# A change to a kernel

A Trainium2 kernel in raw Bass. Each change is traced through the code before it is run; then its result is given, and at the end why.

## The inputs

From the reference program:

~~~python
D_MODEL = 2048
BATCH = 1
SEQ = 256
DEPTH = 1
HG_HEADS = 8
HG_KDIM = 128
HG_VDIM = 128
HG_QF = HG_HEADS * HG_KDIM
HG_WIDTH = HG_HEADS * HG_VDIM
HG_CHUNK = 64
AT_HEADS = 16
AT_KV_HEADS = 2
AT_HEAD_DIM = 64
AT_GROUP = AT_HEADS // AT_KV_HEADS
AT_WIDTH = AT_HEADS * AT_HEAD_DIM
AT_KV_WIDTH = AT_KV_HEADS * AT_HEAD_DIM
WINDOW = 128
BLOCK = 128
D_FF = 4 * D_MODEL
EPS = 1e-6
SPLIT_SIZES = (HG_QF, HG_QF, HG_WIDTH, HG_WIDTH, AT_WIDTH, AT_KV_WIDTH, AT_KV_WIDTH, D_MODEL, D_MODEL)
D_IN = sum(SPLIT_SIZES)
N_DIFF_HEADS = 8
DIFF_QK_DIM = 64
DIFF_V_DIM = 2 * DIFF_QK_DIM
N_DSA_HEADS = 8
DSA_HEAD_DIM = 128
N_IDX_HEADS = 16
IDX_DIM = 64
INDEX_TOPK = 256
D_FF_2 = ((8 * D_MODEL // 3 + 255) // 256) * 256
ROPE_THETA = 500000.0
ROPE_FRACTION = 4
Q_BLOCK = 128
ADA_CHUNKS = 6
RMS_EPS = 1e-6
DIFF_Q = N_DIFF_HEADS * 2 * DIFF_QK_DIM
DIFF_K = N_DIFF_HEADS * 2 * DIFF_QK_DIM
DIFF_V = N_DIFF_HEADS * DIFF_V_DIM
DSA_Q = N_DSA_HEADS * DSA_HEAD_DIM
IDX_K = IDX_DIM
def setup_inputs(seed=0):
    out = dict(first_inputs(seed))
    for name, value in second_inputs(seed + 1).items():
        if name != "x":
            out[name + "_2"] = value
    return out
def setup_inputs(seed=0):
    import zlib
    import numpy as np
    out = dict(_drawn_inputs(seed))
    spreads = {}
    factors = {'q_norm': 3.48,
     'k_norm': 3.366,
     'sinks': 6.792,
     'g_attn_pre_2': 3.259,
     'g_attn_post_2': 4.676,
     'g_ffn_pre_2': 3.479,
     'g_ffn_post_2': 4.841,
     'lambda_q1_2': 64.0,
     'lambda_k1_2': 200.0,
     'lambda_q2_2': 4.103,
     'g_diff_sub_2': 5.543}
    for name, (base, spread) in spreads.items():
        noise = np.random.default_rng([zlib.crc32(name.encode()), seed]).standard_normal(out[name].shape)
        drawn = base * np.exp(spread * noise) if base else spread * noise
        out[name] = __import__('jax').numpy.asarray(drawn.astype(out[name].dtype))
    for name, factor in factors.items():
        out[name] = (out[name] * factor).astype(out[name].dtype)
    return out
~~~

## The kernel

This version passes the check below. Parts that the changes do not touch are left out, as marked.

~~~python
from contextlib import ExitStack
import numpy as np
import concourse.bass as bass
from concourse import mybir
F32 = mybir.dt.float32
F32R = mybir.dt.float32r
I32 = mybir.dt.int32
ACT = mybir.ActivationFunctionType
ALU = mybir.AluOpType
AX = mybir.AxisListType
P = 128
T = 256
D = 2048
ND = D // P
EPS = 1e-6
NEG = -1e30
TAKEN = -3e38
TOPK = 64
SC = 3 * P
QT = (slice(0, P), slice(P, SC))
# ... lines 21 to 23 left out
C_NMIX, C_NFFN, C_GAPRE, C_GAPOST, C_GFPRE, C_GFPOST, C_C, C_LB, C_HG, C_GD, C_QN, C_KN = (
# ... lines 25 to 30 left out
        self.panel = before.panel + sum(before.steps) if before else 0
        self.step = before.step + len(before.steps) if before else 0
        self.steps = steps
L1 = Layer(None, [4] * 11)
LGY = Layer(L1, [4, 2] * 8)
L4 = Layer(LGY, [4] * 4)
LF1 = Layer(L4, [4] * 32)
L7 = Layer(LF1, [4] * 11)
L8 = Layer(L7, [4] * 4)
LF2 = Layer(L8, ([4] * 12) * 2 + [4] * 6 + [3] * 4)
# ... lines 41 to 46 stand in the diff
N_SMALL = 10
def build(nc, x, norm_mix, w_in, lb_logits, hg_norm, q_norm, k_norm, sinks, w_hg_out, w_at_out,
          w_out, norm_ffn, w_up, w_down, c_2, positions_2, w_ada_2, b_ada_2, g_attn_pre_2,
# ... lines 50 to 52 left out
    xt_spill = nc.dram_tensor("xt_spill", (P, ND * T), F32, kind="Internal").ap()
    ctx = ExitStack()
    with ctx:
# ... lines 56 to 64 left out
        ada_acc = at("ada_acc", [P, 1024], F32, 120)
# ... lines 66 to 94 left out
        ada_ring1 = [ada_w[:, 0, :], ada_w[:, 1, :], ada_more1[:, 0, :], ada_more1[:, 1, :]]
        ada_ring2 = [ada_w[:, 0, :], ada_w[:, 1, :], ada_more2[:, 0, :], ada_more2[:, 1, :]]
        bada = cols[:, NCOL:NCOL + 96]
        csil = sm_cols[:, 0:16]
# ... lines 99 to 112 left out
        gf = sm_cols[:, 112:128]
# ... lines 114 to 145 left out
        ps = ctx.enter_context(nc.psum_tensor("ps", [P, 8, 512], F32))
        sems = {}
        def sem(name):
            if name not in sems:
                sems[name] = ctx.enter_context(nc.semaphore(name))
            return sems[name]
        raw_loaded = [sem(f"raw_loaded{i}") for i in range(RAW_SLOTS)]
# ... lines 153 to 159 stand in the diff
            v = w[0].rearrange("(k p) n -> p k n", p=P)
            return v[:, k0:k0 + (kt or v.shape[1]), :]
        win, win2 = kview(w_in), kview(w_in_2)
        G_HG, G_AT = 5376, 5376 + D
        @block.sync
        def _(sp):
            slots = raw[:].rearrange("p s (k n) -> p s k n", k=KT_PANEL)
            def load(p, slot, parts):
                sp.wait_ge(wl_ready, 2 * p + 2)
                for n, (c0, width, src) in enumerate(parts):
                    inc = 16 if n < len(parts) - 1 else PANEL_INC - 16 * n
# ... lines 171 to 176 stand in the diff
            with sp.Fori(0, 5) as i:
                for s in range(2):
                    for k in range(4):
                        load(8 * i + 4 * s + k, k, [(0, 512, win[:, 4 * k:4 * k + 4, bass.ds(1024 * i + 512 * s, 512)])])
# ... lines 181 to 189 stand in the diff
                              (256, 256, ks(win, k)[:, :, bass.ds(n0 + G_AT, 256)])])
                    for k in range(2):
                        load(LGY.panel + 24 * i + 6 * s + 4 + k, (6 * s + 4 + k) % 4,
                             [(0, 256, ks(whg, k)[:, :, bass.ds(4 * i + s, 1), :].rearrange("p k c n -> p k (c n)")),
                              (256, 256, ks(wat, k)[:, :, bass.ds(4 * i + s, 1), :].rearrange("p k c n -> p k (c n)"))])
            sp.wait_ge(sem("swa_out_lo"), 8)
            sp.dma_start(xt[:].rearrange("p j t -> p (j t)"), xt_spill).then_inc(sem("xt_reloaded"), 16)
            def plain(lay, w, steps):
                with sp.Fori(0, steps // 2) as i:
                    for s in range(2):
                        for k in range(4):
# ... lines 201 to 206 stand in the diff
                for s in range(4):
# ... lines 208 to 229 stand in the diff
                             [(0, 512, wd2[:, bass.ds(16 * c + 4 * k, 4), 512 * s:512 * s + 512])])
            tail = LF2.panel + 96
            for s in range(6):
                for k in range(4):
                    load(tail + 4 * s + k, k, [(0, 256, ks(wg, k)[:, :, 4096 + 256 * s:4352 + 256 * s]),
                                               (256, 256, ks(wu, k)[:, :, 4096 + 256 * s:4352 + 256 * s])])
            for s in range(4):
                for k in range(3):
                    load(tail + 24 + 3 * s + k, (3 * s + k) % 4,
                         [(0, 512, wd2[:, 32 + 4 * k:36 + 4 * k, 512 * s:512 * s + 512])])
            out_v = out[0].rearrange("(t p) d -> p t d", p=P)
            for q in range(4):
                sp.wait_ge(sem("out_rows"), 2 * q + 2)
                sp.dma_start(out_v[:, :, 512 * q:512 * q + 512], xout[:, :, 512 * q:512 * q + 512]
                             ).then_inc(sem("out_stored"), 16)
            sp.wait_ge(sem("out_stored"), 64)
# ... lines 246 to 254 left out
        NORM_FFN, NORM_A, NORM_MIXED, NORM_F, NORM_FF = range(5)
# ... lines 256 to 259 left out
        FILL_MIX, FILL_MIXED, FILL_FFN, FILL_A, FILL_ATT, FILL_F = range(6)
# ... lines 261 to 272 left out
        def vsems(name):
            return {s: sem(f"{name}_{s}") for s in (
                "scored", "masked", "peaked", "maxed", "expd", "weighted", "turned", "pt_ready", "mixed",
                "out_hi", "out_lo")}
        SWA = dict(groups=4, sm=smw1, pt=pt1, outs=4, tiles=2, free="out_lo", steps=9, s=vsems("swa"),
# ... lines 278 to 282 left out
        DIFF = dict(groups=4, sm=smw2, pt=pt2, outs=2, tiles=2, free="out_hi", steps=8, s=vsems("diff"),
# ... lines 284 to 288 left out
        DSA = dict(groups=2, sm=smw2, pt=pt2, outs=4, tiles=4, free="out_hi", steps=8, s=vsems("dsa"),
                   q=lambda g, m, qt: z[:, Z_SQ + 4 * g + m, qt * P:(qt + 1) * P],
                   k=lambda g, m: z[:, Z_SK, :],
                   v=lambda g, o, kt: vts[:, kt, :],
                   src=lambda o: o,
# ... lines 294 to 335 stand in the diff
                last = len(tiles) - 1
                for h in range(2 * panels):
                    slot = (2 * p + h) % WH_SLOTS
                    if split is not None:
                        pe.wait_ge(split[0], split[1] + 2 * h + 2)
                    pe.wait_ge(wl_ready, 2 * (p + dp) + h + 9)
                    for n, (c0, m) in enumerate(tiles):
                        b = bank(t, n)
                        for kk in range(2):
                            k = 2 * h + kk
                            end = k == 4 * panels - 1
                            x2 = rhs(n, k)
                            w0 = 512 * kk + c0
                            nc.tensor.matmul(ps[0:m, b, :], wh[:, slot, w0:w0 + m], x2, start=k == 0, stop=False)
                            mm = nc.tensor.matmul(ps[0:m, b, 0:T], wl[:, slot, w0:w0 + m], x2[:, 0:T],
                                                  start=False, stop=end)
# ... lines 352 to 358 stand in the diff
            def ada_sums(chunk, t, dt):
                pe.wait_ge(tile_summed, 4 * (t + dt) + 4)
                pe.wait_ge(ada_used, 16 * chunk + 20)
                for j in range(8):
                    mm = nc.tensor.matmul(ps[:, bank(t, 0), j:j + 1], ada_acc[:, j * P:(j + 1) * P], ones[:, 0:1],
                                          start=True, stop=True)
                mm.then_inc(ada_summed, 1)
            FULL = [(0, P), (P, P), (2 * P, P), (3 * P, P)]
            def from_hs(n, k):
# ... lines 368 to 370 left out
            def norm_sums(k, t):
                if k in AT_ONCE:
                    for j in range(4):
# ... lines 374 to 377 left out
                        mm.then_inc(sem("squares_read"), 1)
                else:
                    pe.wait_ge(tile_summed, 4 * t + 4)
# ... lines 381 to 388 left out
            def pair_sums(ns, b):
                for n in ns:
                    _, kind, row, _ = pair_norms[n]
# ... lines 392 to 474 left out
            pe.wait_ge(sem("hs_lo"), 8)
            for s in range(2):
                if s:
                    pe.wait_ge(sem("hs_lo"), ND)
                step(4 * s, 0, s, 0, FULL, from_hs, split=(sem("hs_lo"), 0) if s == 0 else None)
# ... lines 480 to 533 left out
            pe.wait_ge(tile_summed, 4 * LGY.step + 8)
# ... lines 535 to 555 left out
            attention(SWA)
            pe.wait_ge(SWA["s"]["out_lo"], 8)
            def from_heads(n, k):
                return (ohg if n < 2 else oat)[:, k, :]
# ... lines 560 to 572 stand in the diff
            def ffn_chunk(c, first=False):
                for s in range(4):
# ... lines 575 to 596 stand in the diff
                                 start=True, stop=True).then_inc(sem("rope_turned"), 1)
            def rope_turns(s):
                pe.wait_ge(tile_summed, 4 * (L7.step + s + 1) + 4)
                for j, r in enumerate(ropes_of(s)):
                    rope_turn(r, bank(L7.step + s + 1, 1 + j))
            for s in ROPE_STEPS:
# ... lines 603 to 611 stand in the diff
            for r in range(15, 18):
                pe.wait_ge(sem("rope_sin"), 15 if r < 17 else 16)
# ... lines 614 to 647 left out
            with pe.Fori(0, 2) as i:
                for s in range(2):
                    step(L8.panel + 4 * s, 8 * i, L8.step + s, 2 * i, FULL, from_hs,
                         split=(sem("hs_lo"), ND * FILL_ATT) if s == 0 else None)
            norm_sums(NORM_MIXED, LF2.step)
            pe.wait_ge(sem("rooted"), NORM_MIXED + 1)
            norm_sums(NORM_F, LF2.step)
            ff2_lo = sem("ff2_lo")
            with pe.Fori(0, 2) as c:
                for s in range(8):
                    step(LF2.panel + 4 * s, 48 * c, LF2.step + s, 12 * c, FULL, from_hs,
# ... lines 659 to 665 stand in the diff
                step(LF2.panel + 120 + 3 * s, 0, LF2.step + 30 + s, 0, FULL, from_ff, panels=3,
                     split=(ff2_lo, 32) if s == 0 else None)
# ... lines 668 to 676 left out
        def _(act):
            def feed(h, dp):
                if h >= N_HALVES:
                    return
                slot, q = (h // 2) % RAW_SLOTS, h % 2
                if q == 0:
                    act.wait_ge(raw_loaded[slot], PANEL_INC * (h // 8 + 1) + PANEL_INC // 4 * dp)
                act.wait_ge(half_used, h + 2 * dp + 1)
                nc.scalar.activation(wh[:, h % WH_SLOTS, :], raw[:, slot, HALF * q:HALF * (q + 1)], ACT.Copy
                                     ).then_inc(wh_ready, 1)
            def copy_halves(t, dt, p_end, dp, widths=(P, P, P, P)):
                last = len(widths) - 1
                for n, m in enumerate(widths):
                    if n < last:
                        act.wait_ge(tile_done, 3 * (t + dt) + n + 1)
                    else:
                        act.wait_ge(half_used, 2 * (p_end + dp) + 4)
                    act.wait_ge(tile_summed, 4 * (t + dt) + n + 5)
                    nc.scalar.activation(te[0:m, n, :], ps[0:m, bank(t, n), T:2 * T], ACT.Copy
                                         ).then_inc(half_copied, 1 if n < 3 and n < last else 4 - n)
            def square(k, j, ready, n):
                src, first, _, _ = norms[k]
                act.wait_ge(ready, n)
                if j >= 2:
                    if k in AT_ONCE:
                        act.wait_ge(sem("squares_read"), 4 * AT_ONCE.index(k) + j - 1)
# ... lines 703 to 707 left out
            def norm_root(k, t):
                if k in AT_ONCE:
                    act.wait_ge(sem("squares_read"), 4 * AT_ONCE.index(k) + 4)
                else:
                    act.wait_ge(sem("norm_summed"), AHEAD.index(k) + 1)
                nc.scalar.activation(rstd[:, 0, :], ps[:, bank(t, 0), 0:T], ACT.Sqrt, bias=eps, scale=1.0 / D
                                     ).then_inc(sem("rooted"), 1)
            def gain(k, j):
                if k not in RESIDUAL:
                    return
                src, first, col, _ = norms[k]
# ... lines 719 to 783 left out
                    for t in range(v["tiles"]):
# ... lines 785 to 836 left out
            def setup_funcs():
                act.wait_ge(sem("setup_values"), 1)
                nc.scalar.activation(csil, cols[:, C_C:C_C + ND], ACT.Silu).then_inc(sem("setup_funcs"), 1)
                nc.scalar.activation(lbc, lbc, ACT.Exp).then_inc(sem("setup_funcs"), 1)
                nc.scalar.activation(lame, lamd, ACT.Exp).then_inc(sem("setup_funcs"), 1)
# ... lines 842 to 856 left out
            def two_steps(lay, i):
                for s in range(2):
                    p, t = lay.panel + 4 * s, lay.step + s
                    for h in range(8):
                        feed(2 * p + h + 4, 8 * i)
                    copy_halves(t, 2 * i, p + 4, 8 * i)
# ... lines 863 to 923 left out
            def gates_and_outputs(s, i):
                p, t = LGY.panel + 6 * s, LGY.step + 2 * s
                for h in range(8):
                    feed(2 * p + h + 4, 12 * i)
                copy_halves(t, 4 * i, p + 4, 12 * i)
                for n in range(4):
                    act.wait_ge(tile_summed, 4 * (t + 4 * i) + n + 9)
                    nc.scalar.activation(gt[:, n, :], ts[:, n, :], ACT.Sigmoid).then_inc(sem("gate_ready"), 1)
                for h in range(4):
                    feed(2 * p + 12 + h, 12 * i)
                    if s == 7:
                        mixed_high(MIXED_EARLY[h])
                copy_halves(t + 1, 4 * i, p + 6, 12 * i)
# ... lines 937 to 971 left out
            last_steps(LF1.panel + 96 + 16, LF1.step + 28, NORM_A, sem("xt_updated"), 64)
            norm_root(NORM_A, L7.step)
            hs_high(FILL_A, shift=norms[NORM_A][3])
            with act.Fori(0, 3) as i:
                two_steps(L7, i)
            for s in ROPE_STEPS:
                for h in range(8):
                    feed(2 * (L7.panel + 4 * s) + h + 4, 0)
# ... lines 980 to 986 stand in the diff
                nc.scalar.activation(vtd[:, :, 2 * b:2 * b + 2, :],
                                     ps[:, 2 + b, :].rearrange("p (k h c) -> p k h c", k=2, h=2), ACT.Copy
# ... lines 989 to 1015 left out
            def gated(p, dp, t, dt, u):
                for h in range(8):
                    feed(2 * p + h + 4, dp)
                copy_halves(t, dt, p + 4, dp)
                for n in range(2):
                    act.wait_ge(tile_summed, 4 * (t + dt) + n + 9)
                    nc.scalar.activation(gt[:, n, :], ts[:, n, :], ACT.Silu).then_inc(sem("silu_ready"), 1)
                for n in range(2):
                    act.wait_ge(sem("ff2_value"), u[0] + u[1] + n + 1)
                    nc.scalar.activation(ff[:, u[2] + n, 0:T], ts[:, 2 + n, :], ACT.Copy).then_inc(sem("ff2_hi"), 1)
# ... lines 1026 to 1043 left out
        def _(dve):
# ... lines 1045 to 1050 left out
            def feed(h, dp):
                if h >= N_HALVES:
                    return
                slot, q = (h // 2) % RAW_SLOTS, h % 2
                dve.wait_ge(wh_ready, h + 2 * dp + 1)
                nc.vector.tensor_tensor(wl[:, h % WH_SLOTS, :], raw[:, slot, HALF * q:HALF * (q + 1)],
                                        wh[:, h % WH_SLOTS, :], ALU.subtract).then_inc(wl_ready, 1)
# ... lines 1058 to 1074 left out
                                                   op0=ALU.mult, op1=ALU.subtract).then_inc(sem("hs_lo"), 1)
# ... lines 1076 to 1087 left out
                dve.wait_ge(sem("rooted"), k + 1)
# ... lines 1089 to 1092 left out
                                        ).then_inc(sem("hs_lo"), 1)
            def norm_fill(k, fill):
                src, first, gain, _ = norms[k]
# ... lines 1096 to 1099 left out
                            dve.wait_ge(sem("hs_lo"), ND * fill + j - 3)
# ... lines 1101 to 1105 left out
            def norm_residual(k):
                src, first, _, _ = norms[k]
# ... lines 1108 to 1123 left out
            def pair_scale(ns, banks):
                for i, n in enumerate(ns):
                    t0, _, _, gain = pair_norms[n]
# ... lines 1127 to 1131 left out
            def attention(v, low=None, between=None, first=None):
                s, sm, outs = v["s"], v["sm"], v["outs"]
                def mask_and_max(g):
# ... lines 1135 to 1137 left out
                    for m in range(4):
                        dve.wait_ge(s["scored"], 4 * g + m + 1)
                        dst = sm[:, b, m, :]
                        if v is SWA:
                            slope = float(np.float32(2.0) ** np.float32(-8.0 * (4 * g + m + 1) / 16))
                            ins = nc.vector.scalar_tensor_tensor(out=dst, in0=mask[:], scalar=-slope, in1=ps[:, m, 0:SC],
                                                                 op0=ALU.mult, op1=ALU.add)
                        else:
                            scale, add = (0.125, mask) if v is DIFF else (float(P) ** -0.5, selm)
                            ins = nc.vector.scalar_tensor_tensor(out=dst, in0=ps[:, m, 0:SC], scalar=scale, in1=add[:],
# ... lines 1148 to 1150 left out
                    for qt in range(2):
                        ins = nc.vector.tensor_reduce(mx[:, b, :].rearrange("p (m a) -> p m a", a=2)[:, :, qt],
# ... lines 1153 to 1192 left out
                    for t in range(v["tiles"]):
                        i = v["tiles"] * g + t
# ... lines 1195 to 1233 left out
                                               op0=ALU.mult, op1=ALU.subtract).then_inc(sem("hs_lo"), 1)
# ... lines 1235 to 1244 left out
                dve.wait_ge(sem("setup_funcs"), 3)
# ... lines 1246 to 1273 left out
            def to_z(i, s, t):
                for n in range(4):
                    total(t, 2 * i, n, z[:, 8 * i + 4 * s + n, :])
# ... lines 1277 to 1286 left out
            def two_steps(lay, i, finish):
                for s in range(2):
                    p, t = lay.panel + 4 * s, lay.step + s
                    for h in range(8):
                        feed(2 * p + h + 4, 8 * i)
                    finish(i, s, t)
# ... lines 1293 to 1348 left out
            for i in range(10):
# ... lines 1350 to 1359 left out
                if 1 <= i <= 8:
                    h = i - 1
                    dve.wait_ge(sem("hg_kv"), 2 * h + 2)
                    for c in range(3):
                        kv = ps[:, 4 + h % 2, c * P:(c + 1) * P]
                        if c == 0:
                            ins = nc.vector.tensor_copy(st[:, h % 2, 0, :], kv)
                        else:
                            dve.wait_ge(sem("hg_state"), 3 * h + c)
                            ins = nc.vector.scalar_tensor_tensor(
                                out=st[:, h % 2, c, :], in0=st[:, h % 2, c - 1, :],
                                scalar=dl[:, h % 4, c:c + 1], in1=kv, op0=ALU.mult, op1=ALU.add)
                        ins.then_inc(sem("hg_state"), 1)
# ... lines 1373 to 1380 left out
            for j in range(4):
                o = z[:, Z_HI + 2 * j:Z_HI + 2 * j + 2, :]
                dve.wait_ge(sem("pair_normed"), j + 6)
                nc.vector.tensor_tensor(o, o, z[:, Z_HG + 2 * j:Z_HG + 2 * j + 2, :], ALU.mult
                                        ).then_inc(sem("hg_gated"), 1)
            for h in range(8):
                dve.wait_ge(sem("ohg_hi"), h + 1)
# ... lines 1388 to 1393 stand in the diff
                                        bada[:, bass.ds(8 * chunk, 8)], ALU.add).then_inc(ada_read, 1)
            def gates_and_outputs(s, i):
# ... lines 1396 to 1403 stand in the diff
                    if s == 7 and h >= 8:
                        mixed_low(MIXED_EARLY[h - 8])
                dve.wait_ge(sem("gate_ready"), 8 * i + 4 * s + 4)
                for n in range(4):
                    total(t + 1, 4 * i, n, ts[:, n, :])
                for n in range(4):
                    summed(t + 1, 4 * i, n)
                    nc.vector.tensor_tensor(ts[:, n, :], ts[:, n, :], gt[:, n, :], ALU.mult
                                            ).then_inc(sem("gated"), 1)
                for n in range(2):
                    dve.wait_ge(sem("gated"), 8 * i + 4 * s + n + 3)
                    nc.vector.tensor_tensor(z[:, 4 * i + 2 * s + n + Z_MIX, :], ts[:, n, :], ts[:, 2 + n, :],
                                            ALU.add).then_inc(sem("mixture"), 1)
            def mixed_low(tiles):
                for j in tiles:
                    dve.wait_ge(sem("hs_hi"), ND * FILL_MIXED + j + 1)
                    nc.vector.tensor_tensor(hs[:, j, T:2 * T], z[:, Z_MIX + j, :], hs[:, j, 0:T], ALU.subtract
                                            ).then_inc(sem("hs_lo"), 1)
# ... lines 1422 to 1428 left out
            def to_x(i, s, t):
                for n in range(4):
                    total(t, 2 * i, n, ts[:, n, :])
                for n in range(4):
                    summed(t, 2 * i, n)
                    x1 = xt[:, 8 * i + 4 * s + n, :]
                    nc.vector.tensor_tensor(x1, x1, ts[:, n, :], ALU.add).then_inc(sem("xt_updated"), 1)
            last_steps(L4.panel, NORM_FFN, lambda s: to_x(0, s, L4.step + s))
            def ffn_steps(c, steps, first=False):
                for s in steps:
# ... lines 1439 to 1446 stand in the diff
                            fold(NORM_A, s - 5)
                    for n in range(4):
                        total(t, 8 * c, n, ts[:, n, :])
                    if s < 4:
                        u = 4 * s
                        for n in range(4):
                            summed(t, 8 * c, n)
                            nc.vector.tensor_tensor(ts[:, n, :], ts[:, n, :], rstd[:, 0, :], ALU.mult
# ... lines 1455 to 1464 left out
                    else:
                        for n in range(4):
                            summed(t, 8 * c, n)
                            x1 = xt[:, 4 * (s - 4) + n, :]
                            nc.vector.tensor_tensor(x1, x1, ts[:, n, :], ALU.add).then_inc(sem("xt_updated"), 1)
            ffn_steps(0, range(8), first=True)
            with dve.Fori(1, 3) as c:
                ffn_steps(c, range(8))
            ffn_steps(3, range(8))
            def modulate(dst, m0, c0, one):
                link(nc.vector.scalar_tensor_tensor(out=dst, in0=mod[:, m0:m0 + ND], scalar=one,
                                                    in1=cols[:, c0:c0 + ND], op0=ALU.add, op1=ALU.mult))
# ... lines 1477 to 1484 stand in the diff
                if r >= 2:
                    dve.wait_ge(sem("rope_done"), r - 1)
                nc.vector.tensor_tensor(ts[:, 2 * (r % 2):2 * (r % 2) + n, :],
                                        ps[:, b, 0:n * T].rearrange("p (a t) -> p a t", a=n),
                                        trig[:, w, 1, :].unsqueeze(1).to_broadcast([P, n, T]), ALU.mult
# ... lines 1490 to 1493 left out
            def rope_add(r):
                t0, n, _ = ropes[r]
                dve.wait_ge(sem("rope_cos"), r + 1)
                nc.vector.tensor_tensor(z[:, t0:t0 + n, :], z[:, t0:t0 + n, :], ts[:, 2 * (r % 2):2 * (r % 2) + n, :],
                                        ALU.add).then_inc(sem("rope_done"), 1)
            for s in ROPE_STEPS:
# ... lines 1500 to 1507 stand in the diff
                        rope_add(ropes_of(s)[h - 5])
                for n in range(4 if s < 10 else 3):
# ... lines 1510 to 1513 left out
                if r > 15:
                    rope_add(r - 1)
# ... lines 1516 to 1523 stand in the diff
            for i in range(16):
                dve.wait_ge(sem("idx_relu"), i + 1)
                for qt in range(2):
                    if i:
                        dve.wait_ge(sem("idx_added"), 2 * i + qt - 1)
                    nc.vector.scalar_tensor_tensor(out=sc[:, QT[qt]], in0=rl[:, i % 4, QT[qt]],
                                                   scalar=iw[:, qt, i:i + 1], in1=sc[:, QT[qt]],
                                                   op0=ALU.mult, op1=ALU.add).then_inc(sem("idx_added"), 1)
            dve.wait_ge(sem("idx_added"), 32)
            picked = sem("picked")
            def pick(g):
                n = 8 * g
                for _ in range(TOPK // 8 // 4):
                    for find in (True, False):
                        for qt in range(2):
                            if n >= 2:
                                dve.wait_ge(picked, n - 1)
                            if find:
                                ins = nc.vector.max(m8[:, qt, :], sc[:, QT[qt]])
                            else:
                                ins = nc.vector.match_replace(sc[:, QT[qt]], m8[:, qt, :], sc[:, QT[qt]], TAKEN)
                            ins.then_inc(picked, 1)
# ... lines 1546 to 1557 left out
            for j in range(ND):
                dve.wait_ge(sem("hs_hi"), ND * FILL_ATT + j + 1)
                nc.vector.tensor_tensor(hs[:, j, T:2 * T], z[:, Z_DV + j, :], hs[:, j, 0:T], ALU.subtract
                                        ).then_inc(sem("hs_lo"), 1)
            last_steps(L8.panel, NORM_MIXED, lambda s: to_z(0, s, L8.step + s))
# ... lines 1563 to 1571 stand in the diff
                    dve.wait_ge(sem("silu_ready"), u[0] + u[1] + n + 1)
                    summed(t, dt, 2 + n)
                    nc.vector.tensor_tensor(ts[:, 2 + n, :], ts[:, 2 + n, :], gt[:, n, :], ALU.mult
                                            ).then_inc(sem("ff2_value"), 1)
                for n in range(2):
                    dve.wait_ge(sem("ff2_hi"), u[0] + u[1] + n + 1)
                    nc.vector.tensor_tensor(ff[:, u[2] + n, T:2 * T], ts[:, 2 + n, :], ff[:, u[2] + n, 0:T],
                                            ALU.subtract).then_inc(sem("ff2_lo"), 1)
            def accumulate(t, dt, s):
                for n in range(4):
                    total(t, dt, n, ts[:, n, :])
                for n in range(4):
                    summed(t, dt, n)
                    y = z[:, Z_FF2 + 4 * s + n, :]
                    nc.vector.tensor_tensor(y, y, ts[:, n, :], ALU.add).then_inc(sem("ff_added"), 1)
            with dve.Fori(0, 2) as c:
# ... lines 1588 to 1598 stand in the diff
            dve.wait_ge(sem("ff_added"), 48)
            norm_residual(NORM_FF)
# ... lines 1601 to 1649 left out
~~~

## The check

Each version is built for the chip and then run in the instruction-level simulator with its race detector on. The run must end, and the outputs must be finite and agree with the reference within bounds. A version can fail by a data race, a semaphore race, a deadlock, NaN or inf, wrong values, a read of memory that it has not written, or a refusal by the build. The simulator fills memory that was never written with NaN and refuses most reads of bytes that still belong to an earlier tile. The race detector takes semaphore waits and drains, with what follows from them, as order. Queue order serves between TensorE's matmuls and transposes, except in the row-tile case below; on another engine it does not order a compute instruction's write after an earlier compute instruction's read, whatever the distance. It also counts as data races, when nothing orders them, two engines on one PSUM bank and 32-partition quadrant, reads included; two matmuls from different row tiles of one tiling mode into one bank and quadrant; and two Pool instructions in which different Q7 cores both read or both write the same 16 partitions, the cores being counted from each operand's start partition. A wait on an engine's compute instruction covers its earlier compute instructions. Most reads of SBUF or PSUM bytes last written under another tensor's name are refused, padding included.

## Change 1, to the kernel above

~~~diff
--- before.py
+++ after.py
@@ -41,6 +41,7 @@
 N_PANELS = LF2.panel + sum(LF2.steps)
 N_HALVES = 2 * N_PANELS
 WH_SLOTS = 4
+ADA_HALVES = [{0: 0, 2: 1, 5: 2, 7: 3}, {0: 4, 2: 5, 5: 6, 7: 7}, {0: 8, 2: 9, 5: 10, 7: 11}, {0: 12, 1: 13, 2: 14, 3: 15}]
 RAW_SLOTS = 4
 PANEL_INC = 64
 N_VECTORS = 15
@@ -153,7 +154,7 @@
         wh_ready, wl_ready, half_used = sem("wh_ready"), sem("wl_ready"), sem("half_used")
         tile_done, half_copied, tile_summed = sem("tile_done"), sem("half_copied"), sem("tile_summed")
         ada_loaded = [sem(f"ada_loaded{i}") for i in range(4)]
-        ada_scaled, ada_used, ada_summed, ada_read = sem("ada_scaled"), sem("ada_used"), sem("ada_summed"), sem("ada_read")
+        ada_used, ada_summed, ada_read = sem("ada_used"), sem("ada_summed"), sem("ada_read")
         vectors_loaded, small_loaded, x_loaded = sem("vectors_loaded"), sem("small_loaded"), [sem("x_loaded0"), sem("x_loaded1")]
         block = ctx.enter_context(nc.Block())
         def kview(w, k0=0, kt=None):
@@ -171,6 +172,10 @@
                     sp.dma_start(slots[:, slot, :, c0:c0 + width], src).then_inc(raw_loaded[slot], inc)
             def ks(v, k):
                 return v[:, KT_PANEL * k:KT_PANEL * (k + 1)]
+            def ada_load(chunk, k, ring):
+                sp.wait_ge(ada_used, 16 * chunk + k + 1)
+                sp.dma_start(ring[k % 4], w_ada_2[0, k * P:(k + 1) * P, bass.ds(1024 * chunk, 1024)]
+                             ).then_inc(ada_loaded[k % 4], 16)
             for t in range(2):
                 sp.dma_start(xin[:, t, :], x[0, t * P:(t + 1) * P, :]).then_inc(x_loaded[t], 16)
             sp.wait_ge(vectors_loaded, 16 * N_VECTORS)
@@ -181,9 +186,14 @@
             for k in range(4):
                 load(40 + k, k, [(0, 256, ks(win, k)[:, :, 5120:5376])])
             whg, wat = (kview(w).rearrange("p k (c n) -> p k c n", n=256) for w in (w_hg_out, w_at_out))
-            with sp.Fori(0, 2) as i:
+            for i in range(2):
                 for s in range(4):
                     n0 = 1024 * i + 256 * s
+                    if i:
+                        if s == 0:
+                            sp.wait_ge(sem("swa_out_lo"), 8)
+                        for k in range(4):
+                            ada_load(0, 4 * s + k, ada_ring1)
                     for k in range(4):
                         load(LGY.panel + 24 * i + 6 * s + k, (6 * s + k) % 4,
                              [(0, 256, ks(win, k)[:, :, bass.ds(n0 + G_HG, 256)]),
@@ -201,6 +211,7 @@
                             load(lay + 8 * i + 4 * s + k, k,
                                  [(0, 512, w[:, 4 * k:4 * k + 4, bass.ds(1024 * i + 512 * s, 512)])])
             plain(L4.panel, kview(w_out), 4)
+            sp.wait_ge(sem("hs_lo"), 2 * ND)
             wup = kview(w_up)
             wdn = w_down[0].rearrange("(k p) n -> p k n", p=P)
             with sp.Fori(0, 4) as c:
@@ -208,22 +219,33 @@
                     for k in range(4):
                         load(LF1.panel + 32 * c + 4 * s + k, k,
                              [(0, 512, ks(wup, k)[:, :, bass.ds(2048 * c + 512 * s, 512)])])
+                        ada_load(2 * c + 1, 4 * s + k, ada_ring2)
                 for s in range(4):
                     for k in range(4):
                         load(LF1.panel + 32 * c + 16 + 4 * s + k, k,
                              [(0, 512, wdn[:, bass.ds(16 * c + 4 * k, 4), 512 * s:512 * s + 512])])
-            plain(L7.panel, win2, 10)
+                        ada_load(2 * c + 2, 4 * s + k, ada_ring2)
+            for s in range(10):
+                for k in range(4):
+                    load(L7.panel + 4 * s + k, k, [(0, 512, ks(win2, k)[:, :, 512 * s:512 * s + 512])])
+                    if (s, k) == (1, 0):
+                        sp.wait_ge(sem("rooted"), 2)
+                    if 1 <= s <= 4:
+                        ada_load(9, 4 * (s - 1) + k, ada_ring1)
             for k in range(4):
                 load(L7.panel + 40 + k, k, [(0, 336, ks(win2, k)[:, :, 5120:5456])])
             plain(L8.panel, kview(w_o_2), 4)
             wg, wu = kview(w_gate_2), kview(w_up_2)
             wd2 = w_down_2[0].rearrange("(k p) n -> p k n", p=P)
+            sp.wait_ge(sem("squares_read"), 4)
             with sp.Fori(0, 2) as c:
                 for s in range(8):
                     for k in range(4):
                         load(LF2.panel + 48 * c + 4 * s + k, k,
                              [(0, 256, ks(wg, k)[:, :, bass.ds(2048 * c + 256 * s, 256)]),
                               (256, 256, ks(wu, k)[:, :, bass.ds(2048 * c + 256 * s, 256)])])
+                        if k < 2:
+                            ada_load(c + 10, 2 * s + k, ada_ring1)
                 for s in range(4):
                     for k in range(4):
                         load(LF2.panel + 48 * c + 32 + 4 * s + k, k,
@@ -294,42 +316,9 @@
                    out=lambda g, o: ps[:, 4 + o, 0:T])
         def bank(t, n):
             return 4 * (t % 2) + n
-        @block.gpsimd
-        def _(pool):
-            pool.wait_ge(SWA["s"]["out_lo"], 8)
-            pool.wait_ge(tile_summed, 4 * LGY.step + 8)
-            def ada_load(chunk, k, ring):
-                pool.wait_ge(ada_used, 16 * chunk + k + 1)
-                pool.dma_start(ring[k % 4], w_ada_2[0, k * P:(k + 1) * P, bass.ds(1024 * chunk, 1024)]
-                               ).then_inc(ada_loaded[k % 4], 16)
-            def ada_chunk(chunk, ring):
-                for k in range(4):
-                    ada_load(chunk, k, ring)
-                for k in range(ND):
-                    w = ring[k % 4]
-                    pool.wait_ge(ada_loaded[k % 4], 64 * chunk + 16 * (k // 4 + 1))
-                    if k == 0:
-                        pool.wait_ge(ada_summed, chunk + 1)
-                    nc.gpsimd.tensor_tensor(w if k else ada_acc[:], w, csil[:, k:k + 1].to_broadcast([P, 1024]),
-                                            ALU.mult).then_inc(ada_scaled if k else ada_used, 1)
-                    if k:
-                        pool.wait_ge(ada_scaled, 15 * chunk + k)
-                        pool.wait_ge(ada_used, 16 * chunk + k + 4)
-                        nc.gpsimd.tensor_tensor(ada_acc[:], ada_acc[:], w, ALU.add).then_inc(ada_used, 1)
-                    if k + 4 < ND:
-                        ada_load(chunk, k + 4, ring)
-            pool.wait_ge(sem("setup_funcs"), 3)
-            with pool.Fori(0, 2) as chunk:
-                ada_chunk(chunk, ada_ring1)
-            pool.wait_ge(sem("hs_lo"), ND * (FILL_MIXED + 1))
-            with pool.Fori(2, 10) as chunk:
-                ada_chunk(chunk, ada_ring2)
-            pool.wait_ge(sem("rooted"), NORM_A + 1)
-            with pool.Fori(10, 12) as chunk:
-                ada_chunk(chunk, ada_ring1)
         @block.tensor
         def _(pe):
-            def step(p, dp, t, dt, tiles, rhs, panels=4, split=None, ada=None, ada_before=None, between=None):
+            def step(p, dp, t, dt, tiles, rhs, panels=4, split=None, ada=None, ada_at=5, ada_before=None, between=None):
                 if ada_before is not None:
                     pe.wait_ge(ada_read, ada_before)
                 pe.wait_ge(tile_summed, 4 * (t + dt) + 4)
@@ -352,7 +341,7 @@
                         if h == 2 * panels - 1 and n < last:
                             mm.then_inc(tile_done, 1 if n < last - 1 else 4 - last)
                     mm.then_inc(half_used, 1)
-                    if ada is not None and h == panels - 1:
+                    if ada is not None and h == ada_at:
                         ada_sums(ada, t + 1, dt)
                     if between is not None and h == panels - 1:
                         between()
@@ -560,13 +549,13 @@
             def gates_and_outputs(s, i, ada=None, ada_before=None):
                 p, t = LGY.panel + 6 * s, LGY.step + 2 * s
                 step(p, 12 * i, t, 4 * i, FULL, from_hs, ada_before=ada_before)
-                step(p + 4, 12 * i, t + 1, 4 * i, FULL, from_heads, panels=2, ada=ada)
+                step(p + 4, 12 * i, t + 1, 4 * i, FULL, from_heads, panels=2, ada=ada, ada_at=1)
             with pe.Fori(0, 2) as i:
                 for s in range(2):
                     gates_and_outputs(s, i)
             for s in range(4, 8):
-                gates_and_outputs(s, 0, ada={4: 0, 7: 1}.get(s), ada_before=1 if s == 5 else None)
-            pe.wait_ge(ada_read, 2)
+                gates_and_outputs(s, 0, ada=0 if s == 7 else None)
+            pe.wait_ge(ada_read, 1)
             for s in range(4):
                 step(L4.panel + 4 * s, 0, L4.step + s, 0, FULL, from_hs,
                      split=(sem("hs_lo"), ND * FILL_MIXED) if s == 0 else None)
@@ -575,22 +564,21 @@
                     if first and s == 1:
                         pe.wait_ge(sem("rooted"), NORM_FFN + 1)
                     step(LF1.panel + 4 * s, 32 * c, LF1.step + s, 8 * c, FULL, from_hs,
-                         ada=2 * c + 2 if s == 3 else None,
+                         ada=2 * c + 1 if s == 3 else None,
                          split=(sem("hs_lo"), ND * FILL_FFN) if first and s == 0 else None,
                          between=(lambda: norm_sums(NORM_FFN, LF1.step + 1)) if first and s == 0 else None)
                 for s in range(4):
                     step(LF1.panel + 16 + 4 * s, 32 * c, LF1.step + 4 + s, 8 * c, FULL, from_ff,
                          split=(sem("ff_lo"), 16 * c) if s == 0 else None,
-                         ada=2 * c + 3 if s == 3 else None, ada_before=2 * c + 3 if s == 0 else None)
-                pe.wait_ge(ada_read, 2 * c + 4)
+                         ada=2 * c + 2 if s == 3 else None, ada_before=2 * c + 2 if s == 0 else None)
+                pe.wait_ge(ada_read, 2 * c + 3)
             ffn_chunk(0, first=True)
             with pe.Fori(1, 4) as c:
                 ffn_chunk(c)
             norm_sums(NORM_A, L7.step)
-            with pe.Fori(0, 3) as i:
-                for s in range(2):
-                    step(L7.panel + 4 * s, 8 * i, L7.step + s, 2 * i, FULL, from_hs,
-                         split=(sem("hs_lo"), ND * FILL_A) if s == 0 else None)
+            for s in range(6):
+                step(L7.panel + 4 * s, 0, L7.step + s, 0, FULL, from_hs,
+                     split=(sem("hs_lo"), ND * FILL_A) if s == 0 else None, ada=9 if s == 5 else None)
             def rope_turn(r, b):
                 t0, n, w = ropes[r]
                 nc.tensor.matmul(ps[:, b, 0:n * T], rot[:, w, :], z[:, t0:t0 + n, :].rearrange("p a t -> p (a t)"),
@@ -603,9 +591,8 @@
                 if s > 6:
                     pe.wait_ge(sem("rope_sin"), 3 * (s - 6))
                 step(L7.panel + 4 * s, 0, L7.step + s, 0, FULL if s < 10 else FULL[:2] + [(2 * P, 80)], from_hs,
-                     ada={6: 10, 10: 11}.get(s), ada_before=11 if s == 7 else None,
+                     ada_before=10 if s == 6 else None,
                      between=lambda s=s: rope_turns(s))
-            pe.wait_ge(ada_read, 12)
             pe.wait_ge(tile_summed, 4 * L8.step + 8)
             nc.tensor.matmul(ps[:, 7, 0:T], dup[0:64, 0, :], z[0:64, Z_IKW, :], start=True, stop=True
                              ).then_inc(sem("keys_doubled"), 1)
@@ -659,7 +646,8 @@
                          split=(sem("hs_lo"), ND * FILL_F) if s == 0 else None)
                 for s in range(4):
                     step(LF2.panel + 32 + 4 * s, 48 * c, LF2.step + 8 + s, 12 * c, FULL, from_ff,
-                         split=(ff2_lo, 16 * c) if s == 0 else None)
+                         split=(ff2_lo, 16 * c) if s == 0 else None, ada=c + 10 if s == 0 else None,
+                         ada_before=c + 11 if s == 1 else None)
             for s in range(6):
                 step(LF2.panel + 96 + 4 * s, 0, LF2.step + 24 + s, 0, FULL, from_hs)
             for s in range(4):
@@ -980,7 +968,7 @@
                 copy_halves(L7.step + s, 0, L7.panel + 4 * s + 4, 0, widths=(P,) * 4 if s < 10 else (P, P, 80))
             keys_out(Z_IK, 1, 2)
             act.dma_start(mask[:], k_causal).then_inc(sem("causal_loaded"), 16)
-            act.wait_ge(ada_read, 12)
+            act.wait_ge(ada_read, 10)
             act.dma_start(spread[:], k_spread).then_inc(sem("spread_loaded"), 16)
             for b in range(4):
                 act.wait_ge(sem("v_turned"), b + 2)
@@ -1388,6 +1376,16 @@
                 nc.vector.tensor_tensor(ohg[:, h, T:2 * T], z[:, Z_HI + h, :], ohg[:, h, 0:T], ALU.subtract
                                         ).then_inc(sem("ohg_lo"), 1)
             attention(SWA, oat)
+            def ada_add(chunk, k, ring):
+                dve.wait_ge(ada_loaded[k % 4], 64 * chunk + 16 * (k // 4 + 1))
+                if k == 0:
+                    dve.wait_ge(ada_summed, chunk + 1)
+                    ins = nc.vector.tensor_scalar(ada_acc[:], ring[0], csil[:, 0:1], None, ALU.mult)
+                else:
+                    dve.wait_ge(ada_used, 16 * chunk + k + 4)
+                    ins = nc.vector.scalar_tensor_tensor(out=ada_acc[:], in0=ring[k % 4], scalar=csil[:, k:k + 1],
+                                                         in1=ada_acc[:], op0=ALU.mult, op1=ALU.add)
+                ins.then_inc(ada_used, 1)
             def ada_close(chunk, t):
                 dve.wait_ge(ada_summed, chunk + 2)
                 nc.vector.tensor_tensor(mod[:, bass.ds(8 * chunk, 8)], ps[:, bank(t, 0), 0:8],
@@ -1396,8 +1394,10 @@
                 p, t = LGY.panel + 6 * s, LGY.step + 2 * s
                 for h in range(12):
                     feed(2 * p + h + 4, 12 * i)
-                    if s in (4, 7) and h == 10:
-                        ada_close(0 if s == 4 else 1, t + 2)
+                    if s >= 4 and h in (1, 3, 5, 7):
+                        ada_add(0, 4 * (s - 4) + h // 2, ada_ring1)
+                    if (s, h) == (7, 10):
+                        ada_close(0, t + 2)
                     if h == 7:
                         for n in range(4):
                             total(t, 4 * i, n, ts[:, n, :])
@@ -1439,8 +1439,10 @@
                     p, t = LF1.panel + 4 * s, LF1.step + s
                     for h in range(8):
                         feed(2 * p + h + 4, 32 * c)
-                        if s % 4 == 3 and h == 5:
-                            ada_close(2 * c + 2 + s // 4, t + 1)
+                        if h in ADA_HALVES[s % 4]:
+                            ada_add(2 * c + 1 + s // 4, ADA_HALVES[s % 4][h], ada_ring2)
+                        if s % 4 == 3 and h == 7:
+                            ada_close(2 * c + 1 + s // 4, t + 1)
                         if first and (s, h) == (0, 6):
                             rstd_of(NORM_FFN)
                         if isinstance(c, int) and c == 3 and s >= 6 and h == 4:
@@ -1477,8 +1479,14 @@
             dve.wait_ge(ada_read, 4)
             modulate(a1, 16, C_GAPRE, 1.0)
             norm_fill(NORM_A, FILL_A)
-            with dve.Fori(0, 3) as i:
-                two_steps(L7, i, to_z)
+            for s in range(6):
+                for h in range(8):
+                    feed(2 * (L7.panel + 4 * s) + h + 4, 0)
+                    if s >= 2 and h in ADA_HALVES[s - 2]:
+                        ada_add(9, ADA_HALVES[s - 2][h], ada_ring1)
+                    if (s, h) == (5, 7):
+                        ada_close(9, L7.step + s + 1)
+                to_z(0, s, L7.step + s)
             def rope_parts(r, b):
                 t0, n, w = ropes[r]
                 dve.wait_ge(sem("rope_turned"), r + 1)
@@ -1500,8 +1508,6 @@
                 t = L7.step + s
                 for h in range(8):
                     feed(2 * (L7.panel + 4 * s) + h + 4, 0)
-                    if s in (6, 10) and h == 4:
-                        ada_close(10 if s == 6 else 11, t + 1)
                     if 4 <= h <= 6:
                         rope_parts(ropes_of(s)[h - 4], bank(t + 1, h - 3))
                     if 5 <= h <= 7:
@@ -1516,8 +1522,6 @@
             rope_add(17)
             modulate(a2, 64, C_GFPRE, 1.0)
             modulate(ga, 32, C_GAPOST, 0.0)
-            dve.wait_ge(ada_read, 12)
-            modulate(gf, 80, C_GFPOST, 0.0)
             dve.wait_ge(sem("causal_loaded"), 16)
             link(nc.vector.tensor_copy(sc[:], mask[:]))
             dve.wait_ge(sem("v_ready"), 7)
@@ -1563,9 +1567,11 @@
             link(nc.vector.memset(z[:, Z_FF2:Z_FF2 + ND, :], 0.0))
             norm_residual(NORM_MIXED)
             norm_fill(NORM_F, FILL_F)
-            def gated(p, dp, t, dt, u):
+            def gated(p, dp, t, dt, u, ada=None):
                 for h in range(8):
                     feed(2 * p + h + 4, dp)
+                    if ada is not None and h in (2, 5):
+                        ada_add(ada[0], ada[1] + h // 5, ada_ring1)
                 for n in range(4):
                     total(t, dt, n, ts[:, n, :])
                 for n in range(2):
@@ -1588,11 +1594,15 @@
                 for s in range(12):
                     p, t = LF2.panel + 4 * s, LF2.step + s
                     if s < 8:
-                        gated(p, 48 * c, t, 12 * c, (16 * c, 2 * s, 2 * s))
+                        gated(p, 48 * c, t, 12 * c, (16 * c, 2 * s, 2 * s), ada=(c + 10, 2 * s))
                     else:
                         for h in range(8):
                             feed(2 * p + h + 4, 48 * c)
+                            if (s, h) == (8, 7):
+                                ada_close(c + 10, t + 1)
                         accumulate(t, 12 * c, s - 8)
+            dve.wait_ge(ada_read, 12)
+            modulate(gf, 80, C_GFPOST, 0.0)
             for s in range(6):
                 gated(LF2.panel + 96 + 4 * s, 0, LF2.step + 24 + s, 0, (32, 2 * s, 2 * s))
             last_steps(LF2.panel + 120, NORM_FF, lambda s: accumulate(LF2.step + 30 + s, 0, s), halves=6)
~~~

### Trace

1. The diff in order.
 - ADA_HALVES maps halves of four steps to k = 0..15.
 - `ada_scaled` is removed.
 - SP gains `ada_load`, on `ada_used` and `ada_loaded`.
 - In LGY, SP unrolls i. For i = 1 it waits `swa_out_lo` 8 and loads chunk 0 into ring1.
 - SP waits `hs_lo` 2*ND before LF1. Chunks 1..8 go into ring2.
 - L7 is unrolled on SP. `rooted` 2 comes after panel 4, then chunk 9 into ring1.
 - SP waits `squares_read` 4 before any LF2 load, then chunks 10 and 11 into ring1.
 - The Pool block is gone, and with it the waits on `swa_out_lo`, `tile_summed`, `setup_funcs`, `hs_lo` and `rooted`.
 - PE: `ada_at`, renumbered chunks, `ada_read` counts moved, L7 unrolled.
 - ACT: `ada_read` 12 becomes 10.
 - DVE: `ada_add`, moved closes, and `modulate(gf...)` now after the LF2 loop.

2. Are the operands of `ada_add` legal? The ring, `ada_acc` and `csil[:, k:k+1]` feed a DVE `tensor_scalar` or `scalar_tensor_tensor`, all fp32. The scalar is a [P, 1] operand, which the Trainium skill's page on VectorE allows. `csil` comes from ACT, and DVE has the printed wait `setup_funcs` 3. This replaces the removed Pool wait.

3. Do the `ada_used` counts fit? PE waits `16 * chunk + 20`, which is 16 adds over an initial 4. `ada_load` k = 0..3 of chunk 0 wait 1..4 and pass. k = 4 waits 5, which is add 0 done, the last reader of slot 0. Add k waits `16*chunk + k + 4`, so the previous add of `ada_acc` is complete. `ada_loaded[k%4]` for k = 5 of chunk 1 is 64 + 32 = 96: four loads of chunk 0 plus two, one at a time because each load waits for its slot's add. These counts close.

4. Can LGY stall on chunk 0? With i = 1, s = 1, SP waits up to `ada_used` 8 before panel 6 of the previous step's numbering. Add 3 sits at h = 7 of step 4, after feed(2p+11), which is panel p+5, the last panel already loaded for that step. Step 7 puts add 15 at h = 7 and PE sums after its second half. `ada_sums` also needs the total made at h = 7. The close is at h = 10, after feed(2p+14), which needs half 2p+10 used. PE reaches that half once the sums pass, and the sums need nothing beyond h = 7. No cycle here.

5. Can LF1 stall? Chunk 2c+1: the load of k = 4 follows panel p+4 and needs add 0 (step 0, h = 0). The load of k = 7 needs add 3 at step 0, h = 7, after feed(2p+11), panel p+5; SP has loaded p+7 by then. In step 3, adds 12..15 fall at h = 0..3, PE sums at h = 5, and the close is at h = 7. The next chunk's first load needs add 12, already possible. The wait `hs_lo` 2*ND is before LF1 panel 0: the MIXED fill feeds L4's first step, and L4's panels are already on their way. It depends on nothing after LF1's loads.

6. L7: the wait `rooted` 2 stands after L7 panel 4. The last LF1 step pre-feeds 2p+4..2p+11, so L7 panels 0 and 1, both loaded before the wait. NORM_A can therefore be rooted, and DVE step 0 next needs panels 2..5. This closes by the placement of `if (s, k) == (1, 0)`.

7. LF2: does the new `sp.wait_ge(sem("squares_read"), 4)` leave the same slack? It is before every LF2 load. The last L8 step has p = L8.panel + 12. Pre-feeding means halves 2p+8..2p+11 are those of LF2.panel and LF2.panel + 1. `gated` in LF2 step 0 starts at feed(2p+4), so the four halves 2p..2p+3 of LF2 must have been fed earlier. Between L8 and `gated`, DVE has only `last_steps(L8.panel, NORM_MIXED, ...)`, the memset, `norm_residual(NORM_MIXED)` and `norm_fill(NORM_F, FILL_F)`. The body of `last_steps` is left out. The running offset, and its override `halves=6` for three-panel steps, place those feeds in it.

8. What does such a feed need? DVE waits `wh_ready` h+1. ACT's feed waits `raw_loaded[slot]` for panel h//2. For LF2.panel only SP's load raises that, and SP is parked on `squares_read` 4. PE finishes L8 without those halves, but that does not release DVE.

9. Who raises `squares_read`? PE does, in `norm_sums` for k in AT_ONCE. The list is left out. The four norms FFN, A, MIXED and FF go through `last_steps`, squared as the steps finish, and the other branch counts `norm_summed` by `AHEAD.index(k)`. That leaves NORM_F for AT_ONCE, index 0, so count 4 would be all of its squares read. If MIXED were also AT_ONCE, its sums would still need all L8 totals. Only an earlier norm, FFN or A, would let the wait pass in time; `fold(NORM_A, s - 5)` and the `last_steps` calls speak against that.

10. The cycle: PE's NORM_F sums follow `pe.wait_ge(sem("rooted"), NORM_MIXED + 1)` and need squares of xt after DVE's `norm_residual(NORM_MIXED)`. That comes after DVE's feed of LF2 panel 0. The feed needs ACT's copy, the copy needs SP's load, and the load stands behind `squares_read` 4. Could the load be already queued? No, SP's program has its first LF2 load after the wait. In the version before, SP had only `wl_ready` there.

11. Remaining places, briefly. In LF2, chunk c+10 loads two k per step, and add 2s+1 is at h = 5. PE sums in step 8, the close is at h = 7 after half 5, and `ada_before` is c+11. Counts: after chunk 10 closes `ada_read` is 11, after chunk 11 it is 12, and `gf` then reads `mod`. ACT's wait of 10 equals chunks 0..9. Whether ring1 and `ada_acc` share bytes with buffers live in LF2 rests on left-out lines.

12. Weighing: the ring and chunk counts hold. The wait before the LF2 loads closes a cycle SP, ACT, DVE, PE, SP on every schedule, provided AT_ONCE starts with NORM_F or MIXED, as the printed calls indicate. An address overlap in LF2 could only be met later. The forecast is a deadlock near the end of L8.

Verdict before the run: it deadlocks (chance of passing: 17 in 100).

### Result

The version deadlocked.

~~~text
DeadlockException: Deadlock detected!
simulate(): machine quiescent with 47 timeline(s) still parked — deadlock:
  core 0 I-1207: parked on SemWait { wait: SyncWait { sync_type: semaphore, id: 114, ant_name: Some("ada_used"), wait_mode: sem_ge_imm, wait_value: Some(149), wait_reg: None }, receive_overhead_ns: 0 }
  core 0 I-16791: parked on SemWait { wait: SyncWait { sync_type: semaphore, id: 101, ant_name: Some("raw_loaded1"), wait_mode: sem_ge_reg, wait_value: None, wait_reg: Some("Activation_tmp_16778") }, receive_overhead_ns: 4 }
  core 0 I-22256: parked on SemWait { wait: SyncWait { sync_type: semaphore, id: 104, ant_name: Some("wh_ready"), wait_mode: sem_ge_imm, wait_value: Some(491), wait_reg: None }, receive_overhead_ns: 7 }
  core 0 I-24495: parked on SemWait { wait: SyncWait { sync_type: semaphore, id: 96, ant_name: Some("barrier_Pool_Activation_PE_DVE_SP_gather"), wait_mode: sem_ge_imm, wait_value: Some(4), wait_reg: None }, receive_overhead_ns: 8 }
[cut]
~~~

## Trying a fix

The first line is SP's: `ada_used` 149 = 16*9 + 4 + 1, the load of chunk 9, k = 4, after L7 panel 8. With the initial 4, it needs add 0 of chunk 9, at DVE s = 2, h = 0, after feeding L7 panel 10. With `L7.panel` = 236, DVE's `wh_ready` 491 is half 490, panel 245: s = 1, h = 6. SP loads that panel only after the wait; ACT is parked on `raw_loaded1`. The message is cut. `if 1 <= s <= 4` set this off: loads must trail adds by a step, as in LF1. Shifting the loads repeats the LF1 pattern. The same slip likely recurs at `squares_read` 4, as steps 7 to 10 found: that wait must follow LF2 panels 0 and 1, before the ring loads.

~~~diff
--- before.py
+++ after.py
@@ -231,6 +231,6 @@
                     if (s, k) == (1, 0):
                         sp.wait_ge(sem("rooted"), 2)
-                    if 1 <= s <= 4:
-                        ada_load(9, 4 * (s - 1) + k, ada_ring1)
+                    if 2 <= s <= 5:
+                        ada_load(9, 4 * (s - 2) + k, ada_ring1)
             for k in range(4):
                 load(L7.panel + 40 + k, k, [(0, 336, ks(win2, k)[:, :, 5120:5456])])
@@ -238,5 +238,4 @@
             wg, wu = kview(w_gate_2), kview(w_up_2)
             wd2 = w_down_2[0].rearrange("(k p) n -> p k n", p=P)
-            sp.wait_ge(sem("squares_read"), 4)
             with sp.Fori(0, 2) as c:
                 for s in range(8):
@@ -245,6 +244,8 @@
                              [(0, 256, ks(wg, k)[:, :, bass.ds(2048 * c + 256 * s, 256)]),
                               (256, 256, ks(wu, k)[:, :, bass.ds(2048 * c + 256 * s, 256)])])
-                        if k < 2:
-                            ada_load(c + 10, 2 * s + k, ada_ring1)
+                        if (s, k) == (0, 1):
+                            sp.wait_ge(sem("squares_read"), 4)
+                        if k >= 2:
+                            ada_load(c + 10, 2 * s + k - 2, ada_ring1)
                 for s in range(4):
                     for k in range(4):
~~~

Load 4 of chunk 9 now follows L7 panel 12, while add 0 needs only panel 10; loads 12 to 15 precede their adds in step 5. In LF2, panels 0 and 1 load before the wait, so L8's last feeds can end, and every ring load still follows it. Each later load needs an add two steps back. The remaining risk is an address overlap of `ada_ring1`, `ada_acc` or `csil` in LF2, which left-out lines decide. A pass is somewhat more likely than not. Chance of passing: 64 in 100.

The patched version passed the check.

The run confirms that the patched version ends with right values; it was not run on a chip. The patch cures the L7 cycle and gives up part of the early loading of chunk 9. The `squares_read` change follows a guess at the left-out `AT_ONCE` and `last_steps`, and no run tested it alone. "Each later load needs an add two steps back" is false for the first four loads of either LF2 chunk: chunk 10's need adds of L7 step 5, and chunk 11's need adds six steps back. "loads must trail adds by a step" is stricter than the cycle asks: load 4 of chunk 9 had only to stand behind L7 panel 10, the last panel that add 0 needs.

## Why change 1 failed

The deciding rule comes from the code: a load put into SP's in-order stream holds back each panel load queued behind it, so the add that frees its slot must not need one of those panels. Before the change, the Pool block waited on `ada_used` in a stream of its own. The Trainium skill's page on debugging hangs names unsatisfiable semaphore waits as a hang cause, so a chip would hang too.

The trace in hindsight. The deadlock was forecast, but not from the wait that stopped the run. Steps 7 to 10 and 12 decided it on `squares_read`, relying on left-out `AT_ONCE` and `last_steps`.

Step 6, "This closes by the placement of `if (s, k) == (1, 0)`", holds for `rooted` 2, which SP got past in the run, but is false as the verdict on L7. It never set the ring loads of chunk 9 against their adds.

Step 12, "a deadlock near the end of L8", is false: the run stopped before L8, in L7 step 1.

The LF2 cycle was not run and stays open. The patched version does not have it: there `squares_read` 4 is awaited only after LF2 panel 1.

The run went past LGY and LF1, which supports steps 4 and 5.

To carry over. When ring loads are merged into a stream of panel loads, compute for each load's wait the loop position of the add that frees its slot. Check that this add, with all that it waits for on other engines, needs no panel queued behind the load. In the adding engine's own stream, it must come before that engine's first feed of the next such panel.
